# A change to a kernel

A Trainium2 kernel in raw Bass. Each change is traced through the code before it is run; then its result is given, and at the end why.

## The inputs

From the reference program:

~~~python
D_MODEL = 1024
BATCH = 1
SEQ = 1024
DEPTH = 1
DEC_BATCH = 8
DEC_SEQ = 1
PAST_LEN = 8192
PAGE_SIZE = 128
MIX_WIDTH = D_MODEL // 4
N_BRANCH = 4
RWKV_HEAD = 64
RWKV_HEADS = MIX_WIDTH // RWKV_HEAD
RWKV_DECAY_LORA = 32
RWKV_AAA_LORA = 32
RWKV_GATE_LORA = 64
RWKV_PROJ = 3 * MIX_WIDTH + RWKV_DECAY_LORA + RWKV_AAA_LORA + RWKV_GATE_LORA
RWKV_GN_EPS = 64e-5
POOL_WINDOWS = (2, 4, 8, 16)
POOL_GROUPS = 4
POOL_GROUP_WIDTH = MIX_WIDTH // POOL_GROUPS
POOL_HIST = 15
CONV_KERNEL = 31
CONV_HIST = CONV_KERNEL - 1
CONV_LN_EPS = 1e-5
SSM_HEAD_DIM = 64
SSM_HEADS = MIX_WIDTH // SSM_HEAD_DIM
SSM_GROUPS = 2
SSM_STATE = 128
SSM_CONV_KERNEL = 4
SSM_CONV_HIST = SSM_CONV_KERNEL - 1
SSM_CHUNK = 128
SSM_CONV_DIM = MIX_WIDTH + 2 * SSM_GROUPS * SSM_STATE
SSM_PROJ = MIX_WIDTH + SSM_CONV_DIM + SSM_HEADS
OFF_POOL = RWKV_PROJ
OFF_CONV = OFF_POOL + MIX_WIDTH
OFF_SSM = OFF_CONV + 2 * MIX_WIDTH
OFF_GATE = OFF_SSM + SSM_PROJ
IN_PROJ = OFF_GATE + N_BRANCH * D_MODEL
~~~

The reference program's inputs, by name, type and shape:

~~~text
x_prompt: float32 [1, 1024, 1024]
x_sample: float32 [8, 1, 1024]
state_rwkv_shift: float32 [1, 8, 896]
state_rwkv_wkv: float32 [1, 8, 4, 64, 64]
state_pool: float32 [1, 8, 15, 256]
state_conv: float32 [1, 8, 30, 256]
state_ssm_conv: float32 [1, 8, 3, 768]
state_ssm: float32 [1, 8, 4, 64, 128]
norm_mix_g: float32 [1, 1024]
w_in: float32 [1, 1024, 6788]
rwkv_mu: float32 [1, 896]
rwkv_w0: float32 [1, 256]
rwkv_w2: float32 [1, 32, 256]
rwkv_a0: float32 [1, 256]
rwkv_a2: float32 [1, 32, 256]
rwkv_g2: float32 [1, 64, 256]
rwkv_kk: float32 [1, 256]
rwkv_ka: float32 [1, 256]
rwkv_rk: float32 [1, 4, 64]
rwkv_ln_g: float32 [1, 256]
rwkv_ln_b: float32 [1, 256]
pool_w: float32 [1, 4, 64, 64]
pool_scale: float32 [1, 256]
conv_w: float32 [1, 31, 256]
conv_b: float32 [1, 256]
conv_ln_g: float32 [1, 256]
conv_ln_b: float32 [1, 256]
ssm_conv_w: float32 [1, 4, 768]
ssm_conv_b: float32 [1, 768]
ssm_dt_bias: float32 [1, 4]
ssm_a_log: float32 [1, 4]
ssm_d: float32 [1, 4]
ssm_norm_g: float32 [1, 256]
w_branch: float32 [1, 4, 256, 1024]
w_out: float32 [1, 1024, 1024]
norm_ffn_g: float32 [1, 1024]
moe_router_group_w: float32 [1, 1024, 4]
moe_router_group_b: float32 [1, 4]
moe_router_expert_w: float32 [1, 1024, 16]
moe_router_expert_b: float32 [1, 16]
moe_w_gate: float32 [1, 16, 1024, 256]
moe_w_up: float32 [1, 16, 1024, 256]
moe_w_down: float32 [1, 16, 256, 1024]
final_norm_g: float32 [1024]
~~~

## The kernel

This version passes the check below. Parts that the changes do not touch are left out, as marked.

~~~python
from contextlib import ExitStack
import numpy as np
import concourse.bass as bass
from concourse import mybir
F32 = mybir.dt.float32
I32 = mybir.dt.int32
ALU = mybir.AluOpType
ACT = mybir.ActivationFunctionType
AX = mybir.AxisListType.X
P = 128
D = 1024
TP = 1024
NSMP = 8
T = TP + NSMP
KT = D // P
NCH = 3
CW = T // NCH
PAD = 30
PW = PAD + T
HD = 64
RC = 64
SC = 128
NITER = TP // SC
CONVK = 31
SSMK = 4
POOLH = 15
NE = 16
NG = 4
HID = 256
BR = 4
DECAY_SCALE = float(np.exp(-0.5))
S_POOL, S_CA, S_CG, S_Z, S_XBC, S_R, S_K, S_V, S_LORA = 0, 2, 4, 6, 8, 14, 16, 18, 20
NSLOT = 21
O_POOL, O_RWKV, O_CONV, O_SSM = 0, 2, 4, 6
# ... lines 35 to 37 left out
N_W = N_OUT0
G_PRE, G_TURN = 4, 3
G_POST = BR * KT - G_PRE - G_TURN * NITER
NTT = (T + P - 1) // P
HALF = D // 2
NS = 4
S = P // NS
NSLOTS = (2 * T + NE * (S - 1)) // S
STEPS = (NSLOTS + NS - 1) // NS
ROUND = 1.5 * 2 ** 23
VEC = {}
# ... lines 49 to 55 left out
NVEC = _n
CST = {}
# ... lines 58 to 63 left out
NCST = _n
NORM_EPS, LN_EPS, GN_EPS = 1e-6, 1e-5, 64e-5
NSMALL_IN = 4 + 2 + 2 + 6
NSMALL_OUT = 1 + 2 + 6 + 1
PER_TURN = 9
LEVELS = (2, 4, 8, 16, 32)
def constants():
    c = np.zeros((P, NCST), np.float32)
    def put(name, a):
        o, w = CST[name]
        c[:a.shape[0], o:o + w] = a.reshape(a.shape[0], w)
# ... lines 75 to 78 left out
    def level_up(b):
        return (((i[:, None] // (2 * b)) == (i[None, :] // (2 * b))) & ((i[:, None] // b) % 2 == 0)
                & ((i[None, :] // b) % 2 == 1)).astype(np.float32)
# ... lines 82 to 104 left out
    def __init__(self, eng, sem):
        self.eng, self.sem, self.n, self.base = eng, sem, 0, 0
    def __call__(self, ins):
        ins.then_inc(self.sem, 1)
        self.n += 1
        self.eng.wait_ge(self.sem, self.base + self.n)
    def enter(self, i, per):
        self.n0, self.per = self.n, per
        self.base = i * per
    def leave(self, turns):
        assert self.n - self.n0 == self.per, (self.n - self.n0, self.per)
        self.n += self.per * (turns - 1)
        self.base = 0
def build(nc, ins, outs):
    ctx = ExitStack()
    with ctx:
        def sb(name, shape):
            return ctx.enter_context(nc.sbuf_tensor(name, shape, F32))
        sems = {}
        def sem(name):
            if name not in sems:
                sems[name] = ctx.enter_context(nc.semaphore(name))
            return sems[name]
        gate_scratch = nc.dram_tensor("gate_scratch", (P, BR * KT, T), F32, kind="Internal").ap()
        h2_rows = nc.dram_tensor("h2_rows", (T, D), F32, kind="Internal").ap()
        y2_rows = nc.dram_tensor("y2_rows", (2 * T + STEPS * P, D), F32, kind="Internal").ap()
# ... lines 131 to 134 left out
        HO = NSLOT * PW
        PR = arena[:, 0:HO].rearrange("p (s w) -> p s w", s=NSLOT)
        H = arena[:, HO:HO + KT * T].rearrange("p (k t) -> p k t", k=KT)
# ... lines 138 to 155 left out
        SCRW = 10700
        scr = sb("scr", [P, SCRW])
        tick = sb("tick", [P, 4])
        idx = ctx.enter_context(nc.sbuf_tensor("idx", [P, 2 * STEPS], I32))
        exps = ctx.enter_context(nc.sbuf_tensor("exps", [P, STEPS, 2, NS], I32))
        ps = ctx.enter_context(nc.psum_tensor("ps", [P, 8, 512], F32))
        def carve(start, *shape):
            n = int(np.prod(shape))
            assert start + n <= SCRW, (start, shape)
            a = scr[:, start:start + n]
            if len(shape) == 1:
                return a
            names = "abcd"[:len(shape)]
            return a.rearrange(f"p ({' '.join(names)}) -> p {' '.join(names)}",
                               **{k: v for k, v in zip(names, shape)})
        def v(name, j=0, w=1):
            o = VEC[name][0] + j
            return vec[:, o:o + w]
        def cc(name, j=0, w=None):
            o, full = CST[name]
            return cst[:, o + j:o + (j + w if w else full)]
        ident, ones, bones, tri = cc("ident"), cc("ones"), cc("bones"), cc("tri")
        def chunk(c):
            return slice(c * CW, (c + 1) * CW)
        def row(slot, a=0, b=T):
            return PR[:, slot, PAD + a:PAD + b]
        def rows(slot, n, a=0, b=T):
            return PR[:, slot:slot + n, PAD + a:PAD + b]
        def ps3(b, w=CW):
            return ps[:, b:b + 3, 0:w]
        def as3(ap):
            return ap.rearrange("p (c w) -> p c w", c=NCH)
        x_t = carve(0, KT, T)
        X_PARTS = ((0, 1), (1, 2), (2, 4), (4, 6), (6, 8))
        STG = stage[:, :, :].rearrange("p a b -> p (a b)")
        RS0 = STG
        SG, AA, LL, TM = carve(0, 2, T), carve(2 * T, 2, T), carve(4 * T, 2, T), carve(6 * T, 2, T)
        PA, PB = carve(8 * T, PW), carve(8 * T + PW, PW)
        RESET = STG[:, 0:TP]
        SW = carve(0, NSMP, 2, HD)
        XE = [carve(1024 * (1 + j), NSMP, 2, HD) for j in range(2)]
        SH = carve(3072, NSMP, 2, P)
        BE = carve(5120, NSMP, 2, P)
        W2 = carve(7168, NSMP, 2, P)
        dsm = carve(9216, 16, 16)
        XS = carve(9472, 6, NSMP)
        XSS = carve(9520, 6, NSMP)
        XSW = carve(9568, 6, NSMP, SSMK)
        CHW = carve(8 * T + 2 * PW, NSMP, CONVK)
        KR = carve(0, 4, 2, P)
        BT, KTB, VV = carve(1024, 4, P), carve(1536, 4, P), carve(2048, 4, P)
        NL, NLB, X1, TT, U = (carve(2560 + 512 * j, 4, P) for j in range(5))
        BM, MK = carve(5120, 4, 2, P), carve(6144, 4, 2, P)
        VT, BTT, KTT = (carve(7168 + 512 * j, 4, P) for j in range(3))
        XN, SA, ST = (carve(8704 + 256 * j, 2, P) for j in range(3))
        PCS = carve(9472, 2, 2)
        XC = carve(9480, 6, SC)
        HT = carve(10248, 2, P)
        ACB, EE, EA = NL, NLB, X1
        XDT, XTE = carve(7168, 2, P), carve(7424, 2, P)
        BTOK, GM = carve(7680, 2, P), carve(8192, 2, P)
        SX, SZ = carve(6144, 6, SC), carve(6912, 2, SC)
        DAI, DTI, AT, TE, DEC = (smallv2[:, 4 * j:4 * j + 4] for j in range(5))
        V1, V2, V3, V4, V5 = (carve(2 * j * T, 2, T) for j in range(5))
        block = ctx.enter_context(nc.Block())
        def bc(ap, shape):
            return ap.to_broadcast(shape)
        def mid(ap, n):
            return ap.unsqueeze(1).to_broadcast([ap.shape[0], n, ap.shape[1]])
        def last(ap, n):
            return ap.unsqueeze(len(ap.shape)).to_broadcast(list(ap.shape) + [n])
        PRF = arena
        GB = [PRF[:, S_XBC * PW:S_XBC * PW + BR * T].rearrange("p (b t) -> p b t", b=BR), carve(4 * T, BR, T)]
        GP = carve(8 * T, 2, CW)
        X2 = PRF[:, 8 * PW:8 * PW + NTT * D].rearrange("p (n d) -> p n d", n=NTT)
        WO = [PRF[:, o:o + KT * HALF].rearrange("p (k m) -> p k m", k=KT) for o in (17 * PW, 0)]
        GAIN = wring[:, :, :, :].rearrange("p a k m -> p a (k m)")
        H2 = bb
        HF = carve(0, 2, KT, P)
        w_r = kk[:, 0, 0:KT * 20].rearrange("p (k m) -> p k m", k=KT)
        RO = 3 * T
        LG, EX = carve(RO, NTT, 20), carve(RO + 180, NTT, 4, 4)
        q4 = [carve(RO + 324 + 36 * j, NTT, 4) for j in range(6)]
        q1 = [carve(RO + 540 + NTT * j, NTT) for j in range(7)]
        SS, RSTD = carve(RO + 603, NTT), carve(RO + 612, NTT)
        OH = carve(RO + 621, 2, NTT * NE)
        MEMB = carve(RO + 909, NTT * NE)
        V18 = 2 * NTT
        _o = RO + 1053
        NB, INC, START = (carve(_o + NE * j, NE) for j in range(3))
        POSE = carve(_o + 48, NTT * NE)
        POS, SLOT, ROW = (carve(_o + 192 + V18 * j, V18) for j in range(3))
        _o += 192 + 3 * V18
        TOT, BASE = (carve(_o + NE * NTT * j, NE * NTT) for j in range(2))
        _o += 2 * NE * NTT
        LATER, ECOL, SLT = carve(_o, NE), carve(_o + NE, 1), carve(_o + NE + 1, S)
        _o += NE + 1 + S
        EID, CHG = carve(_o, NSLOTS), carve(_o + NSLOTS, NSLOTS)
        _o += 2 * NSLOTS
        GS, DS = (carve(2 * D + STEPS * j, STEPS) for j in range(2))
        OS = carve(_o, V18, NSLOTS)
        OQ = carve(_o + V18 * NSLOTS, V18, S)
        IDX_T, IDX_Y = idx[:, 0:STEPS], idx[:, STEPS:2 * STEPS]
        DN = [arena[:, 2 * D * j:2 * D * (j + 1)] for j in range(NS)]
        GUW = KT * 2 * HID
        GU = [arena[:, 8 * PW + NTT * D + GUW * j:8 * PW + NTT * D + GUW * (j + 1)] for j in range(NS)]
        MO = RO + 624
        XG, XT, YO = ([carve(MO + D * (2 * q + s), D) for s in range(2)] for q in range(3))
        SIL, ACTB, ATB = carve(MO + 6 * D, HID), carve(MO + 6 * D + HID, HID), carve(MO + 6 * D + 2 * HID, 2, P)
        YG = [[arena[:, o:o + D] for o in ((8 * PW + NTT * D + (2 * n + c) * D) if 2 * n + c < 16 else (2 * n + c - 16) * D
                                           for c in range(2))] for n in range(NTT)]
        YB = [carve(s * D, D) for s in range(3)]
        def rows_of(n):
            return P if n < NTT - 1 else T - P * (NTT - 1)
        @block.sync
        def _(sp):
            sp.dma_start(vec[:], ins["vec"]).then_inc(sem("vec_in"), 16)
            def load_x(q):
                a, b = X_PARTS[q]
                sp.dma_start(x_t[:, a:b, :], ins["x_t"][:, a:b, :]).then_inc(sem(f"x_in{q}"), 16)
            def load(n, slot):
                sp.dma_start(wring[:, slot:slot + 1, :, :].rearrange("p a k m -> p a (k m)"),
                             ins["w_all"][:, bass.ds(n, 1), :]).then_inc(sem(f"w_in{slot}"), 16)
# ... lines 279 to 306 left out
            def look_up(i):
                sp.load(regs[i % 2], exps[0:1, i:i + 1, :, :].rearrange("p a b c -> p (a b c)"))
            def load_gu(i, h):
                w = GUW // 2
                for j in range(NS):
                    e = sp.snap(regs[i % 2][j], donate=False, min_val=0, max_val=NE - 1)
                    f = sp.snap(regs[i % 2][NS + j], donate=False, min_val=0, max_val=1)
                    sp.dma_start(GU[j][:, h * w:(h + 1) * w].unsqueeze(1), gu_e[:, bass.ds(e, 1), h * w:(h + 1) * w], cond=f
                                 ).then_inc(sem(f"gu_in{h}"), 16)
            def load_dn(i):
                for j in range(NS):
                    e = sp.snap(regs[i % 2][j], donate=False, min_val=0, max_val=NE - 1)
                    f = sp.snap(regs[i % 2][NS + j], donate=False, min_val=0, max_val=1)
                    sp.dma_start(DN[j].unsqueeze(1), dn_e[:, bass.ds(e, 1), :], cond=f).then_inc(sem("dn_in"), 16)
            sp.wait_ge(sem("h2_out0"), 16 * 5)
            sp.wait_ge(sem("h2_out1"), 16 * 4)
            sp.wait_ge(sem("routed"), 3)
            look_up(0)
            load_gu(0, 0)
# ... lines 326 to 329 left out
            load_gu(1, 0)
            sp.wait_ge(sem("gu_mm1"), NS)
            load_gu(1, 1)
            for i in range(STEPS - 1):
                if i + 2 < STEPS:
                    look_up(i + 2)
                    sp.wait_ge(sem("gu_mm0"), NS * (i + 2))
                    load_gu(i + 2, 0)
                    sp.wait_ge(sem("gu_mm1"), NS * (i + 2))
                    load_gu(i + 2, 1)
                sp.wait_ge(sem("dn_mm0"), NS * (i + 1))
                sp.wait_ge(sem("dn_mm1"), NS * (i + 1))
                load_dn(i + 1)
            sp.wait_ge(sem("gu_mm1"), NS * STEPS)
            sp.wait_ge(sem("dn_mm1"), NS * STEPS)
            for s in range(2):
                sp.wait_ge(sem(f"yo_out{s}"), 16 * ((STEPS + 1 - s) // 2))
            for n in range(NTT):
                m = rows_of(n)
                for c in range(2):
                    sp.dma_start(YG[n][c][0:m, :], y2_rows[c * T + n * P:c * T + n * P + m, :]).then_inc(sem(f"yg_in{n}"), 16)
            for n in range(NTT):
                m = rows_of(n)
                sp.wait_ge(sem("y_ready"), n + 1)
                sp.dma_start(outs["y"][n * P:n * P + m, :], YB[n % 3][0:m, :]).then_inc(sem(f"y_out{n % 3}"), 16)
            for s in range(3):
                sp.wait_ge(sem(f"y_out{s}"), 16 * 3)
            sp.wait_ge(sem("small_out"), 16 * NSMALL_OUT)
            for c in range(3):
                sp.wait_ge(sem(f"gate_out{c}"), 16 * (BR * KT + 1))
        @block.tensor
        def _(pe):
            def norm_sums():
                pe.wait_ge(sem("cst_in"), 16)
                pe.wait_ge(sem("norm_acc"), KT - 1)
                for h in range(2):
                    pe.matmul(ps[:, 6 + h, :], ones, row(0, 512 * h, 512 * h + 512), start=True, stop=True)
                pe.matmul(ps[:, 2, 400:400 + NSMP], ones, row(0, TP, T), start=True, stop=True).then_inc(sem("norm_sum"), 1)
            def half(slot, c, lo, hi, evac, loaded):
                if lo == 0 and evac is not None:
                    pe.wait_ge(sem("evac"), evac)
                if lo == 0 and c == 0:
                    pe.wait_ge(sem(f"w_in{slot}"), loaded)
                for k in range(lo, hi):
                    mm = pe.matmul(ps[:, c, 0:CW], wring[:, slot, k, :], H[:, k, chunk(c)], start=k == 0, stop=k == KT - 1)
                if hi == KT:
                    mm.then_inc(sem("dense"), 1)
            def pairs(j0, j1):
                with pe.Fori(j0, j1) as j:
                    for c in range(NCH):
                        half(1, c, 0, KT, 6 * j + 3 + c - 2, 16 * j + 16)
                    for c in range(NCH):
                        half(0, c, 0, KT, 6 * j + 6 + c - 2, 16 * j + 32)
# ... lines 383 to 437 left out
            def early_gates(k):
                for _ in range(k):
                    n, c = early.pop(0)
                    half(n % 2, c, 0, KT, 3 * n + c - 2, 16 * (n // 2 + 1))
# ... lines 442 to 496 left out
                    def filler(k):
                        for _ in range(k):
                            j, c, q = fill.pop(0)
                            n = NSLOT + G_PRE + G_TURN * odd + j
                            half(n % 2, c, 2 * q, 2 * q + 2, 6 * G_TURN * i2 + 3 * n + c - 2,
                                 16 * (G_TURN * i2 + n // 2 + 1))
# ... lines 503 to 604 left out
            def late_gates(g):
                n = NSLOT + g
                pe.wait_ge(sem(f"w_in{n % 2}"), 16 * (n // 2 + 1))
                for c in range(NCH):
                    m = 3 * (g - g0) + c
                    if m >= 2:
                        pe.wait_ge(sem("evac"), 3 * (NSLOT + g0) + m - 1)
                    for k in range(KT):
                        mm = pe.matmul(ps[:, 6 + m % 2, 0:CW], wring[:, n % 2, k, :], H[:, k, chunk(c)], start=k == 0,
                                       stop=k == KT - 1)
                    mm.then_inc(sem("dense"), 1)
# ... lines 616 to 667 left out
            def turn(n):
                m, b = rows_of(n), 4 + 2 * (n % 2)
                pe.wait_ge(sem("h2_row"), n + 1)
                if n >= 2:
                    pe.wait_ge(sem("hf_ev"), n - 1)
                for k in range(KT):
                    mm = pe.transpose(ps[:, b + k // 4, (k % 4) * P:(k % 4) * P + m], H2[0:m, n % 2, k * P:(k + 1) * P],
                                      ident[0:m, 0:m])
                mm.then_inc(sem("h2_turn"), 1)
            def logits(n):
                m = rows_of(n)
                pe.wait_ge(sem("hf_ev"), n + 1)
                for k in range(KT):
                    mm = pe.matmul(ps[0:m, 3, 20 * n:20 * n + 20], HF[:, n % 2, k, 0:m], w_r[:, k, :], start=k == 0,
                                   stop=k == KT - 1)
                mm.then_inc(sem("r_mm"), 1)
# ... lines 684 to 701 left out
            logits(NTT - 1)
            pe.wait_ge(sem("routed"), 1)
            for b, m in ((4, tri), (5, ones)):
                mm = pe.matmul(ps[:, b, 0:NTT * NE], m, MEMB.rearrange("p (n e) -> p e n", n=NTT), start=True, stop=True)
            mm.then_inc(sem("slot_mm"), 1)
            pe.wait_ge(sem("routed"), 2)
            pe.matmul(ps[0:1, 7, 0:NSLOTS], ECOL, ident[:, 0:NSLOTS], start=True, stop=True).then_inc(sem("slot_mm"), 1)
            pe.wait_ge(sem("routed"), 4)
            for a in range(V18):
                mm = pe.matmul(ps[0:NSLOTS, 6, 0:S], OS[:, a, :], OQ[:, a, :], start=a == 0, stop=a == V18 - 1)
            mm.then_inc(sem("slot_mm"), 1)
            pe.wait_ge(sem("routed"), 5)
            for j in range(NS):
                pe.matmul(ps[S * j:S * (j + 1), 4, 0:STEPS], SLT[0:NSLOTS, :], ident[0:NSLOTS, STEPS * j:STEPS * (j + 1)],
                          start=True, stop=True).then_inc(sem("slot_mm"), 1)
            def turn_rows(i):
                pe.wait_ge(sem(f"xg_in{i % 2}"), 16 * (i // 2 + 1))
                if i:
                    pe.wait_ge(sem("xt_ev"), i)
                for k in range(KT):
                    mm = pe.transpose(ps[:, 2 + k // 4, (k % 4) * P:(k % 4 + 1) * P], XG[i % 2][:, k * P:(k + 1) * P], ident)
                mm.then_inc(sem("xt_mm"), 1)
            def turn_act(i):
                pe.wait_ge(sem("act"), i + 1)
                if i:
                    pe.wait_ge(sem("at_ev"), i)
                for k in range(2):
                    mm = pe.transpose(ps[:, 4, k * P:(k + 1) * P], ACTB[:, k * P:(k + 1) * P], ident)
                mm.then_inc(sem("at_mm"), 1)
            def gate_up(i):
                pe.wait_ge(sem("xt_ev"), i + 1)
                if i >= 2:
                    pe.wait_ge(sem("act"), i - 1)
                for k in range(KT):
                    if k % 4 == 0:
                        pe.wait_ge(sem(f"gu_in{k // 4}"), 16 * NS * (i + 1))
                    for j in range(NS):
                        mm = pe.matmul(ps[S * j:S * (j + 1), i % 2, :], XT[i % 2][:, k * P + S * j:k * P + S * (j + 1)],
                                       GU[j][:, k * 2 * HID:(k + 1) * 2 * HID], start=k == 0, stop=k == KT - 1)
                        if k % 4 == 3:
                            mm.then_inc(sem(f"gu_mm{k // 4}"), 1)
            def down(i):
                pe.wait_ge(sem("at_ev"), i + 1)
                pe.wait_ge(sem("dn_in"), 16 * NS * (i + 1))
                for h in range(2):
                    if i:
                        pe.wait_ge(sem(f"yo_ev{h}"), i)
                    for k in range(2):
                        for j in range(NS):
                            mm = pe.matmul(ps[S * j:S * (j + 1), 5 + h, :], ATB[:, k, S * j:S * (j + 1)],
                                           DN[j][:, k * D + h * HALF:k * D + (h + 1) * HALF], start=k == 0, stop=k == 1)
                            if k == 1:
                                mm.then_inc(sem(f"dn_mm{h}"), 1)
# ... lines 755 to 765 left out
        def _(act):
            A = nc.scalar.activation
            roots = [0]
            def inverse_root(dst, src):
                roots[0] += 1
                A(dst, src, ACT.Ln).then_inc(sem("logs"), 1)
                act.wait_ge(sem("logs"), roots[0])
                A(dst, dst, ACT.Exp, scale=-0.5).then_inc(sem("roots"), 1)
            for q, (a, b) in enumerate(X_PARTS):
                act.wait_ge(sem(f"x_in{q}"), 16)
# ... lines 776 to 779 left out
            def evac(n, m):
                for c in range(NCH):
                    act.wait_ge(sem("dense"), m + c + 1)
                    act.wait_ge(sem("small_in"), 16 * NSMALL_IN)
                    A(PR[:, bass.ds(n, 1), PAD + c * CW:PAD + (c + 1) * CW], ps[:, c, 0:CW].unsqueeze(1), ACT.Copy
                      ).then_inc(sem("evac"), 1)
# ... lines 786 to 796 left out
            for t in range(2):
                A(TM[:, t, :], row(S_K + t), ACT.Square, scale=v("kkw", t)).then_inc(sem("lora_act"), 1)
            for t in range(2):
                act.wait_ge(sem("evac"), 39)
                A(row(S_CG + t), row(S_CG + t), ACT.Sigmoid).then_inc(sem("lora_act"), 1)
            for n in range(4):
                act.wait_ge(sem("lora_mm"), n + 1)
                dst, b = ((SG, "w0"), (AA, "a0"))[n // 2]
                A(as3(dst[:, n % 2, :]), ps3(3), ACT.Sigmoid, bias=v(b, n % 2)).then_inc(sem("lora_ev"), 1)
            for t in range(2):
                act.wait_ge(sem("k_ss"), t + 1)
# ... lines 808 to 812 left out
            act.wait_ge(sem("c_ready"), 2)
            A(stage[:, :, :], ps3(3), ACT.Copy).then_inc(sem("dt_ev"), 1)
            def gate_tile(g, bank=lambda c: c):
                for c in range(NCH):
                    act.wait_ge(sem("dense"), 3 * (NSLOT + g) + c + 1)
                    act.wait_ge(sem(f"gate_out{c}"), 16 * (g + 1))
                    A(stage[:, c, :], ps[:, bank(c), 0:CW], ACT.Sigmoid).then_inc(sem("evac"), 1)
# ... lines 820 to 847 left out
            def spread(i):
                for w, src in enumerate((kk, PR)):
                    for h in range(2):
                        a = (kk[64 * h:64 * h + 64, :, bass.ds(i * SC, SC)] if w == 0 else
                             PR[64 * h:64 * h + 64, S_R:S_R + 2, bass.ds(i * SC + PAD, SC)])
                        ins_ = A(KR[64 * h:64 * h + 64, :, w, 64 * h:64 * h + 64].rearrange("p (c t) j -> p c t j", c=2),
                                 a.rearrange("p t (c j) -> p c t j", c=2), ACT.Copy)
                ins_.then_inc(sem("kr"), 1)
            def turn(i, more):
                fill = [(j, c) for j in range(G_TURN) for c in range(NCH)]
                done = [0]
                def filler(k):
                    for _ in range(k):
                        done[0] += 1
                        if done[0] % 4:
                            continue
                        j, c = fill.pop(0)
                        act.wait_ge(sem("dense"), 3 * G_TURN * i + 3 * (NSLOT + G_PRE) + 3 * j + c + 1)
                        act.wait_ge(sem(f"gate_out{c}"), 16 * (G_TURN * i + G_PRE + j + 1))
                        A(stage[:, c, :], ps[:, c, 0:CW], ACT.Sigmoid).then_inc(sem("evac"), 1)
# ... lines 868 to 874 left out
                for l in range(5):
                    act.wait_ge(sem("x1"), 5 * i + l + 1)
                    A(X1.rearrange("p a b -> p (a b)"), ps[:, 6, :], ACT.Copy).then_inc(sem("x1c"), 1)
                    filler(3)
                for c2 in range(2):
# ... lines 880 to 892 left out
                act.wait_ge(sem("s1"), 4 * i + 1)
                A(ACB.rearrange("p a b -> p (a b)"), ps[:, 3, :], ACT.Copy).then_inc(sem("acb"), 1)
                act.wait_ge(sem("s1"), 4 * i + 4)
                A(BTOK.rearrange("p a b -> p (a b)"), ps[:, 6, 0:2 * P], ACT.Copy).then_inc(sem("btok"), 1)
                act.wait_ge(sem("acb"), i + 1)
                A(EA, ACB, ACT.Exp).then_inc(sem("ea"), 1)
# ... lines 899 to 918 left out
            def late_gates(g):
                gate_tile(g, lambda c: 6 + (3 * (g - g0) + c) % 2)
# ... lines 921 to 934 left out
            def turned_out(n):
                m, b = rows_of(n), 4 + 2 * (n % 2)
                act.wait_ge(sem("h2_turn"), n + 1)
                if n >= 2:
                    act.wait_ge(sem("r_mm"), n - 1)
                A(HF[:, n % 2, :, 0:m].rearrange("p (a k) m -> p a k m", a=2),
                  ps[:, b:b + 2, :].rearrange("p a (k m) -> p a k m", k=4)[:, :, :, 0:m], ACT.Copy).then_inc(sem("hf_ev"), 1)
            def norm_row(n, done):
                m = rows_of(n)
                act.wait_ge(*done)
                if n:
                    act.wait_ge(sem("row_sq"), n)
                A(STG[0:m, 0:D], X2[0:m, n, :], ACT.Square, accum_out=SS[0:m, n:n + 1]).then_inc(sem("row_sq"), 1)
                act.wait_ge(sem("rs_v"), n + 1)
                A(RSTD[0:m, n:n + 1], RSTD[0:m, n:n + 1], ACT.Sqrt).then_inc(sem("rs_s"), 1)
# ... lines 950 to 957 left out
            act.wait_ge(sem("r_pre"), 2)
            A(q1[4], q1[4], ACT.Exp).then_inc(sem("r_exp"), 1)
            def rows_turned(i):
                act.wait_ge(sem("xt_mm"), i + 1)
                if i >= 2:
                    act.wait_ge(sem("gu_mm1"), NS * (i - 1))
                A(XT[i % 2], ps[:, 2:4, :].rearrange("p a b -> p (a b)"), ACT.Copy).then_inc(sem("xt_ev"), 1)
            def gated(i):
                act.wait_ge(sem("gu_mm1"), NS * (i + 1))
                if i:
                    act.wait_ge(sem("act"), i)
                A(SIL, ps[:, i % 2, 0:HID], ACT.Silu).then_inc(sem("silu"), 1)
            def downed(i):
                act.wait_ge(sem("dn_mm0"), NS * (i + 1))
                if i >= 2:
                    act.wait_ge(sem(f"yo_out{i % 2}"), 16 * (i // 2))
                A(YO[i % 2][:, 0:HALF], ps[:, 5, :], ACT.Copy).then_inc(sem("yo_ev0"), 1)
            rows_turned(0)
            rows_turned(1)
            gated(0)
            for i in range(STEPS):
                if i + 2 < STEPS:
                    rows_turned(i + 2)
                if i + 1 < STEPS:
                    gated(i + 1)
                downed(i)
            for n in range(NTT):
                m = rows_of(n)
                act.wait_ge(sem("comb"), n + 1)
                act.wait_ge(sem("row_sq"), NTT + n)
                A(STG[0:m, 0:D], X2[0:m, n, :], ACT.Square, accum_out=SS[0:m, n:n + 1]).then_inc(sem("row_sq"), 1)
                act.wait_ge(sem("rs_v"), NTT + n + 1)
                A(RSTD[0:m, n:n + 1], RSTD[0:m, n:n + 1], ACT.Sqrt).then_inc(sem("rs_s"), 1)
        @block.vector
        def _(dve):
            link = Link(dve, sem("dve_self"))
            tt, ts, stt = nc.vector.tensor_tensor, nc.vector.tensor_scalar, nc.vector.scalar_tensor_tensor
            MUL, ADD, SUB, MAX, MIN, EQ = ALU.mult, ALU.add, ALU.subtract, ALU.max, ALU.min, ALU.is_equal
            dve.wait_ge(sem("vec_in"), 16)
            def squares_added(k):
                dve.wait_ge(sem("norm_sq"), k + 1)
                if k > 1:
                    dve.wait_ge(sem("norm_acc"), k - 1)
                tt(row(0), row(0), row(k), ADD).then_inc(sem("norm_acc"), 1)
# ... lines 1002 to 1013 left out
            def scaled_evac(n, b):
                for c in range(NCH):
                    dve.wait_ge(sem("dense"), 3 * n + c + 1)
                    tt(row(S_R + n, c * CW, (c + 1) * CW), ps[:, b + c, 0:CW], RS0[:, chunk(c)], MUL).then_inc(sem("evac"), 1)
# ... lines 1018 to 1034 left out
            for t in range(7):
                s = S_R + t
                tt(TM[:, t % 2, 0:TP], PR[:, s, PAD - 1:PAD + TP - 1], row(s, 0, TP), SUB)
                link(tt(TM[:, t % 2, TP:T], shift_in[:, t, :], row(s, TP, T), SUB))
                stt(row(s), TM[:, t % 2, :], v("mu", t), row(s), MUL, ADD).then_inc(sem("lerp"), 1)
            dve.wait_ge(sem("lerp"), 8)
            for t in range(2):
# ... lines 1042 to 1049 left out
            for t in range(2):
# ... lines 1051 to 1053 left out
                link(tt(row(S_K + t), row(S_K + t), AA[:, t, :], MUL))
                stt(TM[:, t, :], row(S_R + t), v("rk", t), row(S_K + t), MUL, MUL).then_inc(sem("rk_prod"), 1)
            nc.vector.tensor_copy(smp[:, 0:3, :, :], rows(S_R, 6, TP, T).rearrange("p (a b) c -> p a b c", a=3))
            dve.wait_ge(sem("pads"), 2)
# ... lines 1058 to 1107 left out
            def by_b(a):
                return a.rearrange("p t b -> p b t")
            def x_exp(n):
                if n >= 2:
                    dve.wait_ge(sem("x_bc"), n - 1)
                tt(XE[n % 2], last(by_b(smp[:, (3, 5, 4, 1, 0)[n], :, :]), HD), im, MUL).then_inc(sem("x_exp"), 1)
            def x_bc(n):
                dve.wait_ge(sem("x_bc"), n + 1)
                b = 3 + 2 * (n % 2)
                return ps[:, b:b + 2, :].rearrange("p a (b c d) -> p (a b) c d", b=4, c=2)
            W = W2[:, 0:4, :, :].rearrange("p a b (c d) -> p (a b c) d", c=2).rearrange("p (a b) d -> p a b d", b=2)
# ... lines 1119 to 1287 left out
            for dt in range(KT):
# ... lines 1289 to 1291 left out
                for b in range(BR):
                    for c in range(NCH):
# ... lines 1294 to 1297 left out
                        if b == 0:
                            tt(dst, ps[:, m % 6, 0:CW], gate, MUL).then_inc(sem("up_ev"), 1)
                        else:
                            tt(GP[:, m % 2, :], ps[:, m % 6, 0:CW], gate, MUL).then_inc(sem("up_ev"), 1)
                            dve.wait_ge(sem("up_ev"), m + 1)
                            ins_ = tt(dst, dst, GP[:, m % 2, :], ADD)
                            if b == BR - 1:
                                ins_.then_inc(sem("merged"), 1)
            def norm_row(n, base, gain, dst, sem_name, free):
                m = rows_of(n)
                rs = RSTD[0:m, n:n + 1]
                dve.wait_ge(sem("row_sq"), base + n + 1)
                ts(rs, SS[0:m, n:n + 1], 1.0 / D, NORM_EPS, MUL, ADD).then_inc(sem("rs_v"), 1)
                dve.wait_ge(sem("rs_s"), base + n + 1)
                link(nc.vector.reciprocal(rs, rs))
                for name, value in free:
                    dve.wait_ge(sem(name), value)
                stt(dst[0:m, :], X2[0:m, n, :], rs, GAIN[0:m, gain, :], MUL, MUL).then_inc(sem(sem_name), 1)
            dve.wait_ge(sem("x_re"), 48)
            for h in range(2):
                for n in range(NTT):
                    m, q = rows_of(n), NTT * h + n
                    dve.wait_ge(sem("out_mm"), q + 1)
                    r_ = X2[0:m, n, h * HALF:(h + 1) * HALF]
                    tt(r_, ps[0:m, q % 3, :], r_, ADD).then_inc(sem("out_ev"), 1)
                    if h == 1:
                        if n == 0:
# ... lines 1325 to 1332 left out
            GL = LG[:, :, 0:4]
            EL = LG[:, :, 4:20].rearrange("p n (g k) -> p n g k", g=4)
            rank = mid(cc("rank4"), 9)
            def first_max(dst, val, top, tmp, mx):
                link(nc.vector.tensor_reduce(top, val, AX, MAX))
                link(tt(tmp, val, last(top, 4), EQ))
                link(tt(tmp, tmp, rank, MUL))
                link(nc.vector.tensor_reduce(mx, tmp, AX, MAX))
                link(tt(dst, tmp, last(mx, 4), EQ))
            first_max(q4[0], GL, q1[0], q4[1], q1[1])
            tt(q4[2], GL, last(q1[0], 4), SUB).then_inc(sem("r_pre"), 1)
            link(tt(EX, EL, last(q4[0], 4), MUL))
            link(nc.vector.tensor_reduce(q4[3], EX.rearrange("p n g k -> p n k g"), AX, ADD))
            first_max(q4[4], q4[3], q1[2], q4[1], q1[1])
            link(stt(q4[3], q4[4], -3e38, q4[3], MUL, ADD))
            first_max(q4[5], q4[3], q1[3], q4[1], q1[1])
            tt(q1[4], q1[3], q1[2], SUB).then_inc(sem("r_pre"), 1)
            link(tt(q4[0], q4[0], last(cc("valid"), 4), MUL))
            for c, choice in enumerate((q4[4], q4[5])):
                ins_ = tt(OH[:, c, :].rearrange("p (n g k) -> p n g k", n=NTT, g=4), last(q4[0], 4),
                          choice.unsqueeze(2).to_broadcast([P, NTT, 4, 4]), MUL)
            link(ins_)
            tt(MEMB, OH[:, 0, :], OH[:, 1, :], ADD).then_inc(sem("routed"), 1)
            link(nc.vector.memset(CHG[0:1, :], 1.0))
            dve.wait_ge(sem("r_exp"), 2)
            link(nc.vector.tensor_reduce(q1[5], q4[2], AX, ADD))
            link(ts(q1[6], q1[4], 1.0, None, ADD))
            link(tt(q1[5], q1[5], q1[6], MUL))
            link(nc.vector.reciprocal(q1[5], q1[5]))
            link(tt(q1[6], q1[5], q1[4], MUL))
            GT_, LE = ALU.is_gt, ALU.is_le
            def nearest(dst, src, shift, scale):
                link(ts(dst, src, shift, scale, ADD, MUL))
                link(ts(dst, dst, ROUND, None, ADD))
                link(ts(dst, dst, -ROUND, None, ADD))
            dve.wait_ge(sem("slot_mm"), 1)
            tiles_e = ps[:, 5, 0:NTT * NE]
            link(nc.vector.tensor_tensor_scan(TOT, cc("restart"), tiles_e, 0.0, MUL, ADD))
            nearest(NB, TOT[:, NTT - 1::NTT], S / 2 - 0.5, 1.0 / S)
            link(nc.vector.tensor_tensor_scan(INC, ones[:, 0:NE], NB, 0.0, MUL, ADD))
            link(ts(LATER, INC, cc("part"), None, LE))
            nc.vector.tensor_reduce(ECOL, LATER, AX, ADD).then_inc(sem("routed"), 1)
            link(tt(START, INC, NB, SUB))
            link(ts(START, START, float(S), -1.0, MUL, ADD))
            link(tt(BASE, TOT, tiles_e, SUB))
            link(tt(BASE.rearrange("p (e n) -> p e n", e=NE), BASE.rearrange("p (e n) -> p e n", e=NE), last(START, NTT), ADD))
            link(tt(POSE.rearrange("p (n e) -> p e n", n=NTT), ps[:, 4, 0:NTT * NE].rearrange("p (e n) -> p e n", n=NTT),
                    BASE.rearrange("p (e n) -> p e n", e=NE), ADD))
            dve.wait_ge(sem("slot_mm"), 2)
            link(ts(EID[0:1, :], ps[0:1, 7, 0:NSLOTS], float(NE - 1), None, MIN))
            e3, c3 = (a_[0:1, :].rearrange("p (j i) -> p j i", j=NS) for a_ in (EID, CHG))
            link(tt(c3[:, :, 1:], e3[:, :, 1:], e3[:, :, 0:STEPS - 1], ALU.not_equal))
            link(nc.vector.tensor_copy(exps[0:1, :, 0, :], e3.rearrange("p j i -> p i j")))
            nc.vector.tensor_copy(exps[0:1, :, 1, :], c3.rearrange("p j i -> p i j")).then_inc(sem("routed"), 1)
            for c in range(2):
                ins_ = tt(OH[:, c, :], OH[:, c, :], POSE, MUL)
            link(ins_)
            link(nc.vector.tensor_reduce(POS, OH.rearrange("p c (n e) -> p (c n) e", n=NTT), AX, ADD))
            nearest(SLOT, POS, 0.5 - S / 2, 1.0 / S)
            link(stt(ROW, SLOT, -float(S), POS, MUL, ADD))
            link(tt(OQ, last(ROW, S), mid(cc("count", 0, S), V18), EQ))
            link(tt(OQ, OQ, last(cc("tokv"), S), MUL))
            tt(OS, last(SLOT, NSLOTS), mid(cc("count", 0, NSLOTS), V18), EQ).then_inc(sem("routed"), 1)
            dve.wait_ge(sem("slot_mm"), 3)
            nc.vector.tensor_copy(SLT[0:NSLOTS, :], ps[0:NSLOTS, 6, 0:S]).then_inc(sem("routed"), 1)
            dve.wait_ge(sem("slot_mm"), 3 + NS)
            VS = ps[:, 4, 0:STEPS]
            link(ts(GS, VS, T + 0.5, -float(T), GT_, MUL))
            link(stt(GS, VS, -1.0, GS, ADD, ADD))
            ts(IDX_T, GS, 0.0, None, MAX).then_inc(sem("routed"), 1)
            link(stt(DS, VS, 0.0, cc("dummy"), EQ, MUL))
            stt(IDX_Y, VS, -1.0, DS, ADD, ADD).then_inc(sem("routed"), 1)
            def gated(i):
                dve.wait_ge(sem("silu"), i + 1)
                if i:
                    dve.wait_ge(sem("at_mm"), i)
                tt(ACTB, SIL, ps[:, i % 2, HID:2 * HID], MUL).then_inc(sem("act"), 1)
            gated(0)
            for i in range(STEPS):
                dve.wait_ge(sem("at_mm"), i + 1)
                if i:
                    dve.wait_ge(sem("dn_mm1"), NS * i)
                nc.vector.tensor_copy(ATB.rearrange("p a b -> p (a b)"), ps[:, 4, 0:2 * P]).then_inc(sem("at_ev"), 1)
                if i + 1 < STEPS:
                    gated(i + 1)
                dve.wait_ge(sem("dn_mm1"), NS * (i + 1))
                if i >= 2:
                    dve.wait_ge(sem(f"yo_out{i % 2}"), 16 * (i // 2))
                nc.vector.tensor_copy(YO[i % 2][:, HALF:D], ps[:, 6, :]).then_inc(sem("yo_ev1"), 1)
            for n in range(NTT):
                m = rows_of(n)
                for c in range(2):
                    dve.wait_ge(sem(f"yg_in{n}"), 32)
                    r_ = X2[0:m, n, :]
                    ins_ = stt(r_, YG[n][c][0:m, :], q1[5 + c][0:m, n:n + 1], r_, MUL, ADD)
                    if c == 0:
                        link(ins_)
                    else:
                        ins_.then_inc(sem("comb"), 1)
                if n:
                    norm_row(n - 1, NTT, 1, YB[(n - 1) % 3], "y_ready", [(f"y_out{(n - 1) % 3}", 16 * ((n - 1) // 3))] if n >= 4 else [])
            norm_row(NTT - 1, NTT, 1, YB[(NTT - 1) % 3], "y_ready", [(f"y_out{(NTT - 1) % 3}", 16 * ((NTT - 1) // 3))])
        @block.gpsimd
        def _(pool):
            link = Link(pool, sem("pool_self"))
            tt, ts = nc.gpsimd.tensor_tensor, nc.gpsimd.tensor_scalar
            nc.gpsimd.memset(PR[:, :, 0:PAD], 0.0).then_inc(sem("pads"), 1)
            pool.wait_ge(sem("x_in2"), 16)
            pool.dma_start(cst[:], ins["cst"]).then_inc(sem("cst_in"), 16)
            for dst, name in ((lora_w, "lora_w"), (pool_w, "pool_w"), (w_dt, "w_dt"),
                              (shift_in, "shift_in")):
                pool.dma_start(dst[:], ins[name]).then_inc(sem("small_in"), 16)
            for dst, name, n in ((pool_h, "pool_h", POOLH), (conv_h, "conv_h", CONVK - 1), (ssm_h, "ssm_h", SSMK - 1)):
                for t in range(dst.shape[1]):
                    pool.dma_start(dst[:, t, :, 0:n], ins[name][:, t, :, :]).then_inc(sem("small_in"), 16)
            pool.wait_ge(sem("evac"), 6)
            link(nc.gpsimd.memset(RESET, 1.0))
# ... lines 1450 to 1485 left out
            pool.wait_ge(sem("pool_diff"), 2)
            def out(name, src, name_sem="small_out"):
                pool.dma_start(outs[name], src).then_inc(sem(name_sem), 16)
            out("pool_tail", pool_tail[:, :, :], "gate_out0")
            for t in range(2):
# ... lines 1491 to 1495 left out
            def gate_store(g, base=0):
                for c in range(NCH):
                    pool.wait_ge(sem("evac"), 3 * base + 3 * (NSLOT + g) + c + 1)
                    pool.dma_start(gate_scratch[:, bass.ds(base + g, 1), chunk(c)], stage[:, c:c + 1, :]
                                   ).then_inc(sem(f"gate_out{c}"), 16)
# ... lines 1501 to 1517 left out
            def spread(i):
                for dst, src in ((BT, bb), (KTB, S_K), (VV, S_V)):
                    for h in range(2):
                        a = (bb[64 * h:64 * h + 64, :, bass.ds(i * SC, SC)] if src is bb else
                             PR[64 * h:64 * h + 64, src:src + 2, bass.ds(i * SC + PAD, SC)])
                        ins_ = nc.gpsimd.tensor_copy(dst[64 * h:64 * h + 64, :, 64 * h:64 * h + 64].rearrange("p (c t) j -> p c t j", c=2),
                                                     a.rearrange("p t (c j) -> p c t j", c=2))
                ins_.then_inc(sem("bkv"), 1)
            def turn(i, more):
                for j in range(G_TURN):
                    if j == 1 and more:
                        pool.wait_ge(sem("turned"), 3 * i + 3)
                        spread(i + 1)
                    gate_store(G_PRE + j, G_TURN * i)
# ... lines 1532 to 1539 left out
            for dt in range(KT):
# ... lines 1541 to 1546 left out
                for c in range(NCH):
                    pool.wait_ge(sem(f"gate_out{c}"), 16 * (BR * KT - (0 if dt else G_POST) + 1))
                pool.dma_start(GB[dt % 2], gate_scratch[:, BR * dt:BR * dt + BR, :]
                               ).then_inc(sem(f"gb_in{dt % 2}"), 16)
            pool.wait_ge(sem("up_ev"), 12 * (KT - 1))
            pool.dma_start(X2[:, 0:NTT - 1, :], ins["x"][0:TP, :].rearrange("(n p) d -> p n d", p=P)
                           ).then_inc(sem("x_re"), 16)
            pool.dma_start(X2[0:NSMP, NTT - 1, :], ins["x"][TP:T, :]).then_inc(sem("x_re"), 16)
            pool.dma_start(w_r, ins["w_r"]).then_inc(sem("x_re"), 16)
            pool.wait_ge(sem("up_mm"), 12 * KT)
            pool.dma_start(GAIN, ins["gains"]).then_inc(sem("gain_in"), 16)
            def gather(i):
                pool.indirect_dma_start(out=XG[i % 2], out_offset=None, in_=h2_rows,
                                        in_offset=bass.IndirectOffsetOnAxis(ap=IDX_T[:, i:i + 1], axis=0)
                                        ).then_inc(sem(f"xg_in{i % 2}"), 16)
            def scatter(i):
                pool.indirect_dma_start(out=y2_rows, out_offset=bass.IndirectOffsetOnAxis(ap=IDX_Y[:, i:i + 1], axis=0),
                                        in_=YO[i % 2], in_offset=None).then_inc(sem(f"yo_out{i % 2}"), 16)
            pool.wait_ge(sem("h2_out0"), 16 * 5)
            pool.wait_ge(sem("h2_out1"), 16 * 4)
            pool.wait_ge(sem("routed"), 6)
            gather(0)
            gather(1)
            pool.wait_ge(sem("routed"), 7)
            for i in range(STEPS + 1):
                if i + 2 < STEPS:
                    pool.wait_ge(sem("xt_mm"), i + 1)
                    gather(i + 2)
                if i:
                    pool.wait_ge(sem("yo_ev0"), i)
                    pool.wait_ge(sem("yo_ev1"), i)
                    scatter(i - 1)
SPECS = [
    ("x_t", (P, KT, T)), ("w_all", (P, N_W, KT * P)), ("vec", (P, NVEC)), ("cst", (P, NCST)), ("lora_w", (P, 2 * P)),
    ("pool_w", (P, 2, P)), ("w_dt", (P, KT, 32)), ("w_r", (P, KT, 20)), ("shift_in", (P, 7, NSMP)),
    ("pool_h", (P, 2, NSMP, POOLH)), ("conv_h", (P, 2, NSMP, CONVK - 1)), ("ssm_h", (P, 6, NSMP, SSMK - 1)),
    ("wkv", (P, NSMP, 2, HD)), ("ssm", (P, NSMP, 2, P)), ("w_gu", (NE * P, KT * 2 * HID)), ("w_dn", (NE * P, 2 * D)),
    ("x", (T, D)), ("gains", (P, 2, D)), ("w_out", (P, 2, KT * HALF)),
]
OUTS = [
# ... lines 1587 to 1591 left out
def pack(I):
    A = {k: np.asarray(x) for k, x in I.items()}
    def fm(a):
        a = np.moveaxis(a, -1, 0)
        return np.moveaxis(a.reshape((a.shape[0] // P, P) + a.shape[1:]), 1, 0)
# ... lines 1597 to 1602 left out
    def tiles(w):
        return w.reshape(KT, P, -1, P).transpose(1, 2, 0, 3)
# ... lines 1605 to 1608 left out
    def put(name, a):
        o, w = VEC[name]
        vec[:, o:o + w] = np.broadcast_to(a, (P, w)) if a.ndim == 1 else a.reshape(P, w)
# ... lines 1612 to 1627 left out
    def state(a):
        return a.reshape(NSMP, 2, 2, HD, -1).transpose(2, 3, 0, 1, 4).reshape(P, NSMP, 2, -1)
# ... lines 1630 to 1644 left out
    def ft(a):
        a = np.moveaxis(a, 0, 1)
        return np.moveaxis(a.reshape((-1,) + a.shape[2:]), 0, -1)
    def heads(a):
        return a.reshape(2, HD, NSMP, 2, -1).transpose(2, 3, 0, 1, 4).reshape(NSMP, 4, HD, -1)
# ... lines 1650 to 1659 left out
def kernel(**inputs):
    import concourse.bacc as bacc
    from concourse.bass_utils import run_bass_kernel_spmd
    nc = bacc.Bacc("TRN2", target_bir_lowering=False, num_devices=1)
    arrays = pack(inputs)
    ins = {n: nc.dram_tensor("in_" + n, s, F32, kind="ExternalInput").ap() for n, s in SPECS}
    outs = {n: nc.dram_tensor("out_" + n, s, F32, kind="ExternalOutput").ap() for n, s in OUTS}
    build(nc, ins, outs)
    r = run_bass_kernel_spmd(nc, [{"in_" + n: arrays[n] for n, _ in SPECS}], core_ids=[0])
    return unpack({n: r.results[0]["out_" + n] for n, _ in OUTS})
~~~

## The check

Each version is built for the chip and then run in the instruction-level simulator with its race detector on. The run must end, and the outputs must be finite and agree with the reference within bounds. A version can fail by a data race, a semaphore race, a deadlock, NaN or inf, wrong values, a read of memory that it has not written, or a refusal by the build. The simulator fills memory that was never written with NaN and refuses most reads of bytes that still belong to an earlier tile. The race detector takes semaphore waits and drains, with what follows from them, as order. Queue order serves between TensorE's matmuls and transposes, except in the row-tile case below; on another engine it does not order a compute instruction's write after an earlier compute instruction's read, whatever the distance. It also counts as data races, when nothing orders them, two engines on one PSUM bank and 32-partition quadrant, reads included; two matmuls from different row tiles of one tiling mode into one bank and quadrant; and two Pool instructions in which different Q7 cores both read or both write the same 16 partitions, the cores being counted from each operand's start partition. A wait on an engine's compute instruction covers its earlier compute instructions. Most reads of SBUF or PSUM bytes last written under another tensor's name are refused, padding included.

## Change 1, to the kernel above

~~~diff
--- before.py
+++ after.py
@@ -248,13 +248,14 @@
         _o += 192 + 3 * V18
         TOT, BASE = (carve(_o + NE * NTT * j, NE * NTT) for j in range(2))
         _o += 2 * NE * NTT
-        LATER, ECOL, SLT = carve(_o, NE), carve(_o + NE, 1), carve(_o + NE + 1, S)
-        _o += NE + 1 + S
+        LATER, ECOL, SLT = carve(_o, NE), carve(_o + NE, 1), carve(_o + NE + 1, 2, S)
+        _o += NE + 1 + 2 * S
         EID, CHG = carve(_o, NSLOTS), carve(_o + NSLOTS, NSLOTS)
         _o += 2 * NSLOTS
-        GS, DS = (carve(2 * D + STEPS * j, STEPS) for j in range(2))
+        GS, DS, WS = (carve(2 * D + STEPS * j, STEPS) for j in range(3))
         OS = carve(_o, V18, NSLOTS)
-        OQ = carve(_o + V18 * NSLOTS, V18, S)
+        OQ = carve(_o + V18 * NSLOTS, V18, 2, S)
+        W18 = carve(RO + 540 + NTT * 5, V18)
         IDX_T, IDX_Y = idx[:, 0:STEPS], idx[:, STEPS:2 * STEPS]
         DN = [arena[:, 2 * D * j:2 * D * (j + 1)] for j in range(NS)]
         GUW = KT * 2 * HID
@@ -340,14 +341,6 @@
                 sp.wait_ge(sem("dn_mm0"), NS * (i + 1))
                 sp.wait_ge(sem("dn_mm1"), NS * (i + 1))
                 load_dn(i + 1)
-            sp.wait_ge(sem("gu_mm1"), NS * STEPS)
-            sp.wait_ge(sem("dn_mm1"), NS * STEPS)
-            for s in range(2):
-                sp.wait_ge(sem(f"yo_out{s}"), 16 * ((STEPS + 1 - s) // 2))
-            for n in range(NTT):
-                m = rows_of(n)
-                for c in range(2):
-                    sp.dma_start(YG[n][c][0:m, :], y2_rows[c * T + n * P:c * T + n * P + m, :]).then_inc(sem(f"yg_in{n}"), 16)
             for n in range(NTT):
                 m = rows_of(n)
                 sp.wait_ge(sem("y_ready"), n + 1)
@@ -708,12 +701,13 @@
             pe.matmul(ps[0:1, 7, 0:NSLOTS], ECOL, ident[:, 0:NSLOTS], start=True, stop=True).then_inc(sem("slot_mm"), 1)
             pe.wait_ge(sem("routed"), 4)
             for a in range(V18):
-                mm = pe.matmul(ps[0:NSLOTS, 6, 0:S], OS[:, a, :], OQ[:, a, :], start=a == 0, stop=a == V18 - 1)
+                mm = pe.matmul(ps[0:NSLOTS, 6, 0:2 * S], OS[:, a, :], OQ[:, a, :, :].rearrange("p a b -> p (a b)"), start=a == 0, stop=a == V18 - 1)
             mm.then_inc(sem("slot_mm"), 1)
             pe.wait_ge(sem("routed"), 5)
-            for j in range(NS):
-                pe.matmul(ps[S * j:S * (j + 1), 4, 0:STEPS], SLT[0:NSLOTS, :], ident[0:NSLOTS, STEPS * j:STEPS * (j + 1)],
-                          start=True, stop=True).then_inc(sem("slot_mm"), 1)
+            for w, b in enumerate((4, 7)):
+                for j in range(NS):
+                    pe.matmul(ps[S * j:S * (j + 1), b, 0:STEPS], SLT[0:NSLOTS, w, :], ident[0:NSLOTS, STEPS * j:STEPS * (j + 1)],
+                              start=True, stop=True).then_inc(sem("slot_mm"), 1)
             def turn_rows(i):
                 pe.wait_ge(sem(f"xg_in{i % 2}"), 16 * (i // 2 + 1))
                 if i:
@@ -971,10 +965,11 @@
                 act.wait_ge(sem("dn_mm0"), NS * (i + 1))
                 if i >= 2:
                     act.wait_ge(sem(f"yo_out{i % 2}"), 16 * (i // 2))
-                A(YO[i % 2][:, 0:HALF], ps[:, 5, :], ACT.Copy).then_inc(sem("yo_ev0"), 1)
+                A(YO[i % 2][:, 0:HALF], ps[:, 5, :], ACT.Copy, scale=WS[:, i:i + 1]).then_inc(sem("yo_ev0"), 1)
             rows_turned(0)
             rows_turned(1)
             gated(0)
+            act.wait_ge(sem("routed"), 8)
             for i in range(STEPS):
                 if i + 2 < STEPS:
                     rows_turned(i + 2)
@@ -983,7 +978,7 @@
                 downed(i)
             for n in range(NTT):
                 m = rows_of(n)
-                act.wait_ge(sem("comb"), n + 1)
+                act.wait_ge(sem(f"yg_in{n // 2}"), 32)
                 act.wait_ge(sem("row_sq"), NTT + n)
                 A(STG[0:m, 0:D], X2[0:m, n, :], ACT.Square, accum_out=SS[0:m, n:n + 1]).then_inc(sem("row_sq"), 1)
                 act.wait_ge(sem("rs_v"), NTT + n + 1)
@@ -1390,11 +1385,12 @@
             link(nc.vector.tensor_reduce(POS, OH.rearrange("p c (n e) -> p (c n) e", n=NTT), AX, ADD))
             nearest(SLOT, POS, 0.5 - S / 2, 1.0 / S)
             link(stt(ROW, SLOT, -float(S), POS, MUL, ADD))
-            link(tt(OQ, last(ROW, S), mid(cc("count", 0, S), V18), EQ))
-            link(tt(OQ, OQ, last(cc("tokv"), S), MUL))
+            link(tt(OQ[:, :, 1, :], last(ROW, S), mid(cc("count", 0, S), V18), EQ))
+            link(tt(OQ[:, :, 0, :], OQ[:, :, 1, :], last(cc("tokv"), S), MUL))
+            tt(OQ[:, :, 1, :], OQ[:, :, 1, :], last(W18, S), MUL)
             tt(OS, last(SLOT, NSLOTS), mid(cc("count", 0, NSLOTS), V18), EQ).then_inc(sem("routed"), 1)
             dve.wait_ge(sem("slot_mm"), 3)
-            nc.vector.tensor_copy(SLT[0:NSLOTS, :], ps[0:NSLOTS, 6, 0:S]).then_inc(sem("routed"), 1)
+            nc.vector.tensor_copy(SLT[0:NSLOTS, :, :].rearrange("p a b -> p (a b)"), ps[0:NSLOTS, 6, 0:2 * S]).then_inc(sem("routed"), 1)
             dve.wait_ge(sem("slot_mm"), 3 + NS)
             VS = ps[:, 4, 0:STEPS]
             link(ts(GS, VS, T + 0.5, -float(T), GT_, MUL))
@@ -1402,6 +1398,9 @@
             ts(IDX_T, GS, 0.0, None, MAX).then_inc(sem("routed"), 1)
             link(stt(DS, VS, 0.0, cc("dummy"), EQ, MUL))
             stt(IDX_Y, VS, -1.0, DS, ADD, ADD).then_inc(sem("routed"), 1)
+            dve.wait_ge(sem("slot_mm"), 3 + 2 * NS)
+            nc.vector.tensor_copy(WS, ps[:, 7, 0:STEPS]).then_inc(sem("routed"), 1)
+            dve.wait_ge(sem("routed"), 8)
             def gated(i):
                 dve.wait_ge(sem("silu"), i + 1)
                 if i:
@@ -1418,19 +1417,9 @@
                 dve.wait_ge(sem("dn_mm1"), NS * (i + 1))
                 if i >= 2:
                     dve.wait_ge(sem(f"yo_out{i % 2}"), 16 * (i // 2))
-                nc.vector.tensor_copy(YO[i % 2][:, HALF:D], ps[:, 6, :]).then_inc(sem("yo_ev1"), 1)
-            for n in range(NTT):
-                m = rows_of(n)
-                for c in range(2):
-                    dve.wait_ge(sem(f"yg_in{n}"), 32)
-                    r_ = X2[0:m, n, :]
-                    ins_ = stt(r_, YG[n][c][0:m, :], q1[5 + c][0:m, n:n + 1], r_, MUL, ADD)
-                    if c == 0:
-                        link(ins_)
-                    else:
-                        ins_.then_inc(sem("comb"), 1)
-                if n:
-                    norm_row(n - 1, NTT, 1, YB[(n - 1) % 3], "y_ready", [(f"y_out{(n - 1) % 3}", 16 * ((n - 1) // 3))] if n >= 4 else [])
+                ts(YO[i % 2][:, HALF:D], ps[:, 6, :], WS[:, i:i + 1], None, MUL).then_inc(sem("yo_ev1"), 1)
+            for n in range(NTT - 1):
+                norm_row(n, NTT, 1, YB[n % 3], "y_ready", [(f"y_out{n % 3}", 16 * (n // 3))] if n >= 3 else [])
             norm_row(NTT - 1, NTT, 1, YB[(NTT - 1) % 3], "y_ready", [(f"y_out{(NTT - 1) % 3}", 16 * ((NTT - 1) // 3))])
         @block.gpsimd
         def _(pool):
@@ -1576,6 +1565,19 @@
                     pool.wait_ge(sem("yo_ev0"), i)
                     pool.wait_ge(sem("yo_ev1"), i)
                     scatter(i - 1)
+            for s in range(2):
+                pool.wait_ge(sem(f"yo_out{s}"), 16 * ((STEPS + 1 - s) // 2))
+            for c in range(2):
+                for g in range(5):
+                    if c:
+                        pool.wait_ge(sem(f"yg_in{g}"), 16)
+                    if g < 4:
+                        a = c * T + 2 * g * P
+                        dst, src = X2[:, 2 * g:2 * g + 2, :], y2_rows[a:a + 2 * P, :].rearrange("(n p) d -> p n d", p=P)
+                    else:
+                        a = c * T + TP
+                        dst, src = X2[0:NSMP, NTT - 1, :], y2_rows[a:a + NSMP, :]
+                    pool.dma_start(dst, src, accum_op=ALU.add).then_inc(sem(f"yg_in{g}"), 16)
 SPECS = [
     ("x_t", (P, KT, T)), ("w_all", (P, N_W, KT * P)), ("vec", (P, NVEC)), ("cst", (P, NCST)), ("lora_w", (P, 2 * P)),
     ("pool_w", (P, 2, P)), ("w_dt", (P, KT, 32)), ("w_r", (P, KT, 20)), ("shift_in", (P, 7, NSMP)),
~~~

### Trace

1. Hunks in order.
- Carves: `SLT` becomes (2, S), `OQ` becomes (V18, 2, S). `WS` is new at 2*D+2*STEPS, `W18` new at RO+540+5*NTT.
- SP: the waits on `gu_mm1`, `dn_mm1` and `yo_out`, and the YG loads, are removed.
- PE: the slot matmul is 2*S wide in bank 6. The token matmuls run for banks 4 and 7, so `slot_mm` ends at 3+2*NS.
- ACT: `downed` scales by `WS`, with a wait on `routed` 8. The final loop waits on `yg_in{n // 2}`.
- DVE: `OQ` has a second half, `SLT` is copied whole, `WS` is copied from bank 7 (`routed` 8), and YO's upper half is scaled. The combine is removed.
- Pool: ten accumulating DMAs add y2_rows into X2.

2. Sizes. T=1032, NTT=9, V18=18, S=32, NS=4. NSLOTS=(2064+496)//32=80, STEPS=20, RO=3096. `_o` runs as follows: RO+1053=4149; +192+54=4395; +288=4683. So LATER is 4683..4698, ECOL is 4699 and SLT is 4700..4763. Its w=0 half is 4700..4731 and its w=1 half 4732..4763. Then `_o`=4764, EID/CHG end at 4924, OS at 6364 and OQ at 7516. SCRW is 10700, so everything fits.

3. W18 starts at 3096+585=3681, which is `q1[5]`, and `q1[6]` follows at 3690. Its 18 columns are therefore (c, n), the order of `POS` from `"p c (n e) -> p (c n) e"`. Both halves are written under `link` before use, so index and weight agree.

4. OQ chain. The EQ result is linked into half 1. Half 0 = half 1 * tokv is linked. Half 1 is then multiplied in place with no link of its own, but the OS instruction behind it does not touch OQ. PE waits `routed` 4, which comes from that later DVE instruction, and a wait covers the engine's earlier ones. This closes.

5. PSUM. The wide slot matmul writes bank 6, columns 0..63, and `SLT` is copied after `slot_mm` 3. Bank 7 was last read by DVE for `EID`. PE writes it again after `routed` 5, a later DVE increment. DVE reads bank 4 (VS) while PE writes bank 7, which are different banks. `WS` is copied after `slot_mm` 3+2*NS=11. The quadrant outputs at partitions 0/32/64/96 are column tiles with the same K rows as before. No bank conflict appears.

6. Which scratch bytes do the expert steps overlay? MO=RO+624=3720. XG[0] is 3720..4743, XG[1] is 4744..5767, XT is 5768..7815, YO is 7816..9863, and SIL onward starts at 9864. XG[0] and XG[1] both overlap the w=1 half of SLT: columns 4732..4743 by XG[0] and 4744..4763 by XG[1], on partitions 0..79.

7. Who reads SLT, and what does the gather wait for? PE runs
`pe.matmul(ps[S * j:S * (j + 1), b, 0:STEPS], SLT[0:NSLOTS, w, :], ...)`
for w=0 (`slot_mm` 4..7), then w=1 (`slot_mm` 8..11). Pool runs `pool.wait_ge(sem("routed"), 6)`, `gather(0)`, `gather(1)`. The `routed` increments are MEMB 1, ECOL 2, exps 3, OS 4, SLT 5, IDX_T 6, IDX_Y 7, WS 8. IDX_T is computed after `dve.wait_ge(sem("slot_mm"), 3 + NS)`, which is 7. That covers the w=0 matmuls only.

8. Does anything else order the w=1 reads before the gathers? The only DVE wait for them is `dve.wait_ge(sem("slot_mm"), 3 + 2 * NS)`, and it sits after the IDX_T increment, so `routed` 6 does not carry it. Pool's other waits there are `h2_out0` and `h2_out1`, which are earlier events. Its `routed` 7 wait follows both gathers in Pool's queue and also precedes the wait on 11 in DVE's. Hence four PE reads of 4732..4763 and two DMA writes to the same bytes are unordered. In the former code SLT was one half, 4700..4731. All four of its readers were under `slot_mm` 7, so `routed` 6 did cover them. The split into two passes opened the gap.

9. Would timing hide it? The Trainium skill's page on DMA puts SWDGE first byte near 1 µs, so the matmuls may well finish first. The detector counts waits and not times, so the pair stays unordered.

10. Other scratch. WS is at 2088..2107, outside HF (0..2047). YB[2] (2048..3071) covers it, but its first write follows `row_sq` 12 from ACT's closing loop, behind all `downed`, and DVE's own `ts` reads. The latter are followed by waits through `yo_ev1`, Pool, `yg_in` and ACT. OQ under XT: ACT writes XT after `xt_mm`, behind the slot matmuls on PE. Both close.

11. Scale operands. `ts` with one PSUM tensor input and an SBUF `[P,1]` scalar is legal, and so is an ACTIVATE with a pointer scale. DVE waits `routed` 8 on itself before using WS, and ACT waits the same. No cycle forms: DVE needs `slot_mm` 11, for which PE needs only `routed` 5. Dummy slots have weight 0 and go to spare rows.

12. Tail. Pool waits `yo_out0` 16*10 and `yo_out1` 16*10, all 20 scatters. Each c=1 accumulate waits `yg_in{g}` 16, so two read-modify-writes of the same X2 bytes are ordered, as the skill's DMA page demands; accumulate from Pool is the allowed engine. ACT waits 32, with n//2 = 0..4. DVE's stt follows through `rs_s`. YB reuse waits `y_out{n % 3}` at 16*(n//3) for n>=3, which matches. SP's stores wait `y_ready`, and SP no longer reads y2_rows.

13. Forecast. The unordered pair is PE's w=1 reads of SLT against the XG gathers, present on every schedule because no wait joins them. It is met before the step loop. No other fault was found. The expected result is a data race report on scratch columns 4732..4763.

Verdict before the run: it fails with a data race (chance of passing: 5 in 100).

### Result

The version failed with a data race.

~~~text
RaceCondition: Single-core race (core 0)
WRITE(scr) without proper synchronization with prior op READ(scr) which is PE instruction #3005, but this WRITE is only synchronized with PE instructions through #3001. The current op is SDMA packets on SWDGE queue 0 (qPoolDynamic) engines 0,1,2,3,4,5,6,7,8,9,10,11,12,13,14,15 (#143 on engine 0).
Prior Instruction I-6086 :  PE Matmult out=[dt.float32@ps_set+396800:[[4096, 32], [1, 20]]] in=[dt.float32@cst_set+60:[[2234, 80], [1, 20]], dt.float32@scr_set+4732:[[10700, 80], [1, 32]]] start_tensor_calc=True stop_tensor_calc=True tile_size=(128, 32) tile_position=(0, 96)  update:S[slot_mm]++1
Current Instruction I-10544 :  PL DMACopy out=[dt.float32@scr_set+3720:[[10700, 128], [1, 1024]]] in=[dt.float32@h2_rows_set:[[1024, 1032], [1, 1024]], dt.int32@idx_set:[[40, 128], [1, 1]], R[Pool_last_index_10542]] queue=qPoolDynamic mode=Copy oob_is_err=True cce_op=AluOpType.bypass single_packet=False ant_dge_precooked=False  update:S[xg_in0]+=16
Prior Instruction Traceback:
  File 
~~~

## Why change 1 failed

Another version passed the same check. Against the failing version:

~~~diff
--- before.py
+++ after.py
@@ -1355,6 +1355,7 @@
             link(tt(q1[5], q1[5], q1[6], MUL))
             link(nc.vector.reciprocal(q1[5], q1[5]))
             link(tt(q1[6], q1[5], q1[4], MUL))
+            link(tt(W18.rearrange("p (c n) -> p c n", c=2), W18.rearrange("p (c n) -> p c n", c=2), mid(cc("valid"), 2), MUL))
             GT_, LE = ALU.is_gt, ALU.is_le
             def nearest(dst, src, shift, scale):
                 link(ts(dst, src, shift, scale, ADD, MUL))
@@ -1391,14 +1392,13 @@
             tt(OS, last(SLOT, NSLOTS), mid(cc("count", 0, NSLOTS), V18), EQ).then_inc(sem("routed"), 1)
             dve.wait_ge(sem("slot_mm"), 3)
             nc.vector.tensor_copy(SLT[0:NSLOTS, :, :].rearrange("p a b -> p (a b)"), ps[0:NSLOTS, 6, 0:2 * S]).then_inc(sem("routed"), 1)
-            dve.wait_ge(sem("slot_mm"), 3 + NS)
+            dve.wait_ge(sem("slot_mm"), 3 + 2 * NS)
             VS = ps[:, 4, 0:STEPS]
             link(ts(GS, VS, T + 0.5, -float(T), GT_, MUL))
             link(stt(GS, VS, -1.0, GS, ADD, ADD))
             ts(IDX_T, GS, 0.0, None, MAX).then_inc(sem("routed"), 1)
             link(stt(DS, VS, 0.0, cc("dummy"), EQ, MUL))
             stt(IDX_Y, VS, -1.0, DS, ADD, ADD).then_inc(sem("routed"), 1)
-            dve.wait_ge(sem("slot_mm"), 3 + 2 * NS)
             nc.vector.tensor_copy(WS, ps[:, 7, 0:STEPS]).then_inc(sem("routed"), 1)
             dve.wait_ge(sem("routed"), 8)
             def gated(i):
~~~

`SLT` now has two halves; the weight half is scratch columns 4732..4763. XG[0] is `carve(MO, D)`, 3720..4743, so 12 columns overlap it. PE's second pass reads that half (`SLT[0:NSLOTS, w, :]`, w=1), raising `slot_mm` to 8..11. DVE writes `IDX_T` and raises `routed` to 6 after `dve.wait_ge(sem("slot_mm"), 3 + NS)`, that is 7, which covers only the first pass. Pool passes `pool.wait_ge(sem("routed"), 6)` and issues `gather(0)`.

The message fits: I-10544 writes from 3720, I-6086 reads 4732 at tile_position (0, 96), the last w=1 matmul. It is PE #3005, and order reaches #3001, exactly four matmuls short.

Hunk 2 moves the wait on `3 + 2 * NS` ahead of the index arithmetic, so `routed` 6 follows all eight reads. That is a cure. In the earlier kernel `SLT` was only 4700..4731 and its four readers were covered by `slot_mm` 7.

The deciding rule, that waits and not elapsed time give order, comes from the check's text and the message. On a chip the missing order is real too, since the Trainium skill's overview calls unsynced concurrent access a real hazard. Whether the gather, with about 1 µs to first byte, ever overtakes four small matmuls was not run.

The trace in hindsight. Steps 6 to 8 decided it, with the right columns and semaphore values. The result agrees with step 9 that the pair is reported as unordered; the message gives no times.

Step 13, "No other fault was found", is incomplete through step 3, "index and weight agree". `OH` is masked by `valid`, but `W18` is not. An invalid row of the last tile has `POS` 0, hence slot 0, row 0, and its unmasked weight is summed there. Wrong values are likely, not run; `valid` and the padding logits stand in left-out lines. The message settles nothing about this, nor about the accumulating tail of step 12.

To carry over. When a buffer under a later overlay gains a second group of readers, check that the semaphore releasing the overlay's first writer is raised after the last of those readers, not just after the first group.
